# A change to a kernel

A Trainium2 kernel in raw Bass. Each change is traced through the code before it is run; then its result is given, and at the end why.

## The inputs

From the reference program:

~~~python
D_MODEL = 1024
BATCH = 1
SEQ = 2048
DEPTH = 1
CHUNK = 64
MEM_LEN = 256
D_CONV = 3 * D_MODEL // 8
CONV_K = 31
D_POOL = 3 * D_MODEL // 8
POOL_WINDOWS = (2, 4, 8, 16)
N_POOL_GROUPS = len(POOL_WINDOWS)
POOL_GROUP = D_POOL // N_POOL_GROUPS
D_MEM = D_MODEL - D_CONV - D_POOL
N_MEM_HEADS = 4
MEM_HEAD_DIM = D_MEM // N_MEM_HEADS
D_MIX = D_CONV + D_POOL + D_MEM
D_IN = 2 * D_CONV + D_POOL + D_MEM
D_FF = 11 * D_MODEL // 4
FFN_K = 3
LN_EPS = 1e-5
DEEPNORM_ALPHA = (2.0 * DEPTH) ** 0.25
DEEPNORM_BETA = (8.0 * DEPTH) ** -0.25
kernel_name = "hybrid_conv_pool_memxattn_deepnorm_encoder"
_drawn_inputs = setup_inputs
def setup_inputs(seed: int = 0) -> dict:
    key = jax.random.key(seed)
    ks = jax.random.split(key, 24)
    f32 = jnp.float32
    nrm = lambda k, shape, s: jax.random.normal(k, shape, f32) * s
    L = DEPTH
    return {
        "x": nrm(ks[0], (BATCH, SEQ, D_MODEL), 1.0),
        "mem": nrm(ks[1], (BATCH, MEM_LEN, D_MODEL), 1.0),
        "ln0_g": 1.0 + nrm(ks[2], (D_MODEL,), 0.02),
        "ln0_b": nrm(ks[3], (D_MODEL,), 0.02),
        "w_in": nrm(ks[4], (L, D_MODEL, D_IN), D_MODEL ** -0.5),
        "conv_w": nrm(ks[5], (L, CONV_K, D_CONV), CONV_K ** -0.5),
        "conv_b": nrm(ks[6], (L, D_CONV), 0.02),
        "conv_ln_g": 1.0 + nrm(ks[7], (L, D_CONV), 0.02),
        "conv_ln_b": nrm(ks[8], (L, D_CONV), 0.02),
        "pool_w": nrm(ks[9], (L, N_POOL_GROUPS, POOL_GROUP, POOL_GROUP), POOL_GROUP ** -0.5),
        "pool_scale": 1.0 + nrm(ks[10], (L, D_POOL), 0.1),
        "w_mk": nrm(ks[11], (L, D_MODEL, D_MEM), D_MODEL ** -0.5),
        "w_mv": nrm(ks[12], (L, D_MODEL, D_MEM), D_MODEL ** -0.5 * DEEPNORM_BETA),
        "w_out": nrm(ks[13], (L, D_MIX, D_MODEL), D_MIX ** -0.5 * DEEPNORM_BETA),
        "ln1_g": 1.0 + nrm(ks[14], (L, D_MODEL), 0.02),
        "ln1_b": nrm(ks[15], (L, D_MODEL), 0.02),
        "w_up": nrm(ks[16], (L, D_MODEL, 2 * D_FF), D_MODEL ** -0.5),
        "ffn_conv_w": nrm(ks[17], (L, FFN_K, 2 * D_FF), FFN_K ** -0.5),
        "ffn_conv_b": nrm(ks[18], (L, 2 * D_FF), 0.02),
        "w_down": nrm(ks[19], (L, D_FF, D_MODEL), D_FF ** -0.5 * DEEPNORM_BETA),
        "ln2_g": 1.0 + nrm(ks[20], (L, D_MODEL), 0.02),
        "ln2_b": nrm(ks[21], (L, D_MODEL), 0.02),
    }
def setup_inputs(seed=0):
    import zlib
    import numpy as np
    out = dict(_drawn_inputs(seed))
    spreads = {}
    factors = {'mem': 3.846,
     'ln0_g': 2.669,
     'ln0_b': 2.992,
     'conv_b': 7.414,
     'conv_ln_g': 40.429,
     'conv_ln_b': 44.094,
     'w_mk': 4.455,
     'w_mv': 3.731,
     'ln1_g': 2.757,
     'ln1_b': 2.748,
     'ffn_conv_b': 6.926,
     'ln2_g': 8.744,
     'ln2_b': 8.128}
    for name, (base, spread) in spreads.items():
        noise = np.random.default_rng([zlib.crc32(name.encode()), seed]).standard_normal(out[name].shape)
        drawn = base * np.exp(spread * noise) if base else spread * noise
        out[name] = __import__('jax').numpy.asarray(drawn.astype(out[name].dtype))
    for name, factor in factors.items():
        out[name] = (out[name] * factor).astype(out[name].dtype)
    return out
~~~

## The kernel

This version passes the check below. Parts that the changes do not touch are left out, as marked.

~~~python
import concourse.bass as bass
from concourse import mybir
from contextlib import ExitStack
F32 = mybir.dt.float32
F32R = mybir.dt.float32r
ACT = mybir.ActivationFunctionType
ALU = mybir.AluOpType
AX = mybir.AxisListType
P = 128
D = 1024
SEQ = 2048
KT = D // P
# ... lines 13 to 16 left out
HEADS = 4
# ... lines 18 to 21 left out
D_FF = 11 * D // 4
FFB = D_FF // P
# ... lines 24 to 26 left out
ALPHA = 2.0 ** 0.25
EPS = 1e-5
SCALE = HEAD_DIM ** -0.5
# ... lines 30 to 36 left out
def rstd_on_pool(pool, st, half, step):
    n = step[1]
    pool.tensor_tensor(st[:, 13:14], st[:, 13:14], half[:, 1:2], ALU.add).then_inc(step[0], 1)
    pool.wait_ge(step[0], n + 1)
    pool.tensor_tensor(st[:, 14:15], st[:, 13:14], half[:, 0:1], ALU.pow).then_inc(step[0], 1)
    pool.wait_ge(step[0], n + 2)
    step[1] = n + 2
    return pool.tensor_scalar(st[:, 15:16], st[:, 12:13], st[:, 14:15], -1.0, ALU.mult, ALU.mult)
# ... lines 45 to 52 left out
def input_phase(nc, a, x0_d, mix_d):
    CH = 512
    NCH = SEQ // CH
    TT = CH // P
    HALO = CONV_K - 1
    PH = max(POOL_WINDOWS)
    with ExitStack() as ctx:
        sb = lambda n, s, d=F32: ctx.enter_context(nc.sbuf_tensor(n, s, d))
# ... lines 61 to 64 left out
        xt_lo = sb("x0t_lo", [P, KT, CH], F32R)
        xs = sb("x_in", [P, 2, D])
# ... lines 67 to 72 left out
        g_b = sb("ln0_gb", [P, 2, D])
        cw = sb("conv_w", [P, CT, CONV_K])
        cb = sb("conv_b", [P, CT])
        ident = sb("ident0", [P, P])
        half = sb("rstd_consts0", [P, 2])
        st = sb("ln0_stats", [P, TT, 16])
# ... lines 79 to 83 left out
        x_loaded = [sem(f"x_loaded{i}") for i in range(2)]
        raw_loaded = [sem(f"win_loaded{i}") for i in range(2)]
        consts = sem("consts0")
        gb_loaded = sem("gb0_loaded")
# ... lines 88 to 90 left out
        ln_stats = sem("ln0_stats_done")
        ln_var = sem("ln0_var")
        half_ok = sem("half0_ok")
        pchain = sem("pool_chain0")
# ... lines 95 to 101 left out
        evac = sem("proj_evac")
# ... lines 103 to 108 left out
        block = ctx.enter_context(nc.Block())
# ... lines 110 to 117 left out
        def store_mix(sp, c):
            at = c * CH
            def rows(r, n):
# ... lines 121 to 128 left out
        def _(sp):
            load_x(sp, 0, 0)
            load_x(sp, 0, 1)
            sp.dma_start(g_b[:, 0, :], a["ln0_g"].rearrange("(o n) -> o n", o=1).to_broadcast((P, D))).then_inc(gb_loaded, 16)
            sp.dma_start(g_b[:, 1, :], a["ln0_b"].rearrange("(o n) -> o n", o=1).to_broadcast((P, D))).then_inc(gb_loaded, 16)
# ... lines 134 to 153 left out
        def _(pool):
            build_identity(nc, pool, ident, ident_ok)
            pool.memset(half[:, 0:1], -0.5).then_inc(half_ok, 1)
            pool.memset(half[:, 1:2], EPS).then_inc(half_ok, 1)
            pool.wait_ge(half_ok, 2)
            with pool.Fori(0, NCH) as c:
                step = [pchain, 0]
                for u in range(TT):
                    pool.wait_ge(ln_var, c * TT + u + 1)
                    rstd_on_pool(pool, st[:, u, :], half, step).then_inc(ln_stats, 1)
                pool.sem_clear(pchain)
        @block.tensor
        def _(pe):
            def chunk(c):
# ... lines 168 to 178 left out
                for n, j in enumerate(order):
                    if n >= 6:
                        pe.wait_ge(evac, c * JT + n - 5)
# ... lines 182 to 191 left out
        def _(act):
            def norm(c, u):
                act.wait_ge(ln_stats, c * TT + u + 1)
# ... lines 195 to 197 left out
                act.activation(x0[:, u, :], xs[:, u % 2, :], ACT.Identity, bias=st[:, u, 15:16], scale=st[:, u, 14:15]).then_inc(x0_norm, 1)
            def split_hi(c):
                for n in range(2 * TT):
                    u, b = n // 2, n % 2
                    act.wait_ge(tp_ready, 2 * TT * c + n + 1)
                    act.activation(xt_hi[:, 4 * b:4 * b + 4, u * P:(u + 1) * P], tp[:, b, :].rearrange("p (k t) -> p k t", k=4), ACT.Copy).then_inc(hi_done, 1)
            def evacuate(c):
                for n, j in enumerate(order):
                    act.wait_ge(proj, c * JT + n + 1)
                    src = wb[:, n % 6, :]
                    if j < CT:
                        ins = act.activation(vg[:, 0, j, 0:CH], src, ACT.Copy)
                    elif j < 2 * CT:
                        ins = act.activation(vg[:, 1, j - CT, 0:CH], src, ACT.Sigmoid)
                    elif j < 3 * CT:
                        ins = act.activation(pin[:, j - 2 * CT, PH:PH + CH], src, ACT.Copy)
                    else:
                        act.wait_ge(q_stored, 16 * c)
                        ins = act.activation(qb[:, j - 3 * CT, :], src, ACT.Copy)
                    ins.then_inc(evac, 1)
# ... lines 218 to 220 left out
            for k in range(KT):
                act.wait_ge(raw_loaded[k % 2], 16 * (k // 2 + 1))
                act.activation(w_hi[:, k, :], cp[:, k % 2, 0:D_IN], ACT.Copy).then_inc(win_hi, 1)
# ... lines 224 to 230 left out
        def _(dve):
            made = [0]
            def link(ins):
                made[0] += 1
                ins.then_inc(chain, 1)
                dve.wait_ge(chain, made[0])
            def reset():
                dve.sem_clear(chain)
                made[0] = 0
            def stats(c, u):
                dve.wait_ge(x_loaded[u % 2], 16 * (c * (TT // 2) + u // 2 + 1))
                dve.bn_stats(st[:, u, 0:6], xs[:, u % 2, 0:512])
                link(dve.bn_stats(st[:, u, 6:12], xs[:, u % 2, 512:1024]))
                dve.bn_aggr(st[:, u, 12:14], st[:, u, 0:12]).then_inc(ln_var, 1)
            def affine(c, u):
                dve.wait_ge(x0_norm, c * TT + u + 1)
                link(dve.tensor_tensor(x0[:, u, :], x0[:, u, :], g_b[:, 0, :], ALU.mult))
                dve.tensor_tensor(x0[:, u, :], x0[:, u, :], g_b[:, 1, :], ALU.add).then_inc(x0_ready, 1)
# ... lines 249 to 254 left out
            def split_lo(c):
                for n in range(2 * TT):
                    u, b = n // 2, n % 2
                    dve.wait_ge(hi_done, 2 * TT * c + n + 1)
                    part = (slice(None), slice(4 * b, 4 * b + 4), slice(u * P, (u + 1) * P))
                    dve.tensor_tensor(xt_lo[part], tp[:, b, :].rearrange("p (k t) -> p k t", k=4), xt_hi[part].bitcast(F32), ALU.subtract).then_inc(lo_done, 1)
            conv_of = lambda t: cp[:, 0, t * CH:(t + 1) * CH]
            def gate(c, t):
                dve.wait_ge(evac, c * JT + 2 * t + 2)
                link(dve.tensor_tensor(glu[:, t, HALO:HALO + CH], vg[:, 0, t, 0:CH], vg[:, 1, t, 0:CH], ALU.mult))
            def conv(tiles):
                at = made[0]
                n = len(tiles)
                for k in range(CONV_K):
                    for i, t in enumerate(tiles):
                        src = glu[:, t, k:k + CH]
                        if k == 0:
                            ins = dve.tensor_scalar(conv_of(t), src, cw[:, t, 0:1], cb[:, t:t + 1], ALU.mult, ALU.add)
                        else:
                            dve.wait_ge(chain, at + (k - 1) * n + i + 1)
                            ins = dve.scalar_tensor_tensor(out=conv_of(t), in0=src, scalar=cw[:, t, k:k + 1], in1=conv_of(t), op0=ALU.mult, op1=ALU.add)
                        if k < CONV_K - 1:
                            ins.then_inc(chain, 1)
                        else:
                            ins.then_inc(conv_done, 1)
                made[0] = at + (CONV_K - 1) * n
            def pool(c):
                s_a, s_b = vg[:, 0, :, :], vg[:, 1, :, :]
                L = PH + CH
                dve.wait_ge(evac, c * JT + 3 * CT)
# ... lines 285 to 320 left out
            dve.wait_ge(gb_loaded, 32)
# ... lines 322 to 336 left out
def mixing_phase(nc, a, x0_d, mix_d, x1_d):
    CH = 256
    NCH = SEQ // CH
    TT = CH // P
    MT = MEM // P
    with ExitStack() as ctx:
        sb = lambda n, s, d=F32: ctx.enter_context(nc.sbuf_tensor(n, s, d))
# ... lines 344 to 360 left out
        g_b = sb("ln1_gb", [P, 2, D])
# ... lines 362 to 368 left out
        ident = sb("ident1", [P, P])
        half = sb("rstd_consts1", [P, 2])
        st = sb("ln1_stats", [P, 2, 16])
# ... lines 372 to 393 left out
        x_loaded = [sem(f"x0_loaded{i}") for i in range(2)]
# ... lines 395 to 421 left out
        ln_stats = sem("ln1_stats_done")
        ln_var = sem("ln1_var")
        half_ok = sem("half1_ok")
        pchain = sem("pool_chain1")
        ln_norm = sem("ln1_norm")
# ... lines 427 to 429 left out
        block = ctx.enter_context(nc.Block())
# ... lines 431 to 450 left out
        def load_chunk(sp, c, s):
            sp.dma_start(mc[:, s, :, :], mix_d[:, bass.ds(c * CH, CH)].rearrange("(k p) s -> p k s", p=P)).then_inc(mc_loaded[s], 16)
        def store_x1(sp, c, u):
            sp.wait_ge(x1_ready, c * TT + u + 1)
            sp.dma_start(x1_d[bass.ds(c * CH + u * P, P), :], r1[:, u, :]).then_inc(x1_stored[u], 16)
        def load_x0(sp, c, u):
            if not (isinstance(c, int) and c == 0):
                sp.wait_ge(y_used, 2 * ((c - 1) * TT + u) + 2)
            sp.dma_start(xr[:, u, :], x0_d[bass.ds(c * CH + u * P, P), :]).then_inc(x_loaded[u], 16)
        @block.sync
        def _(sp):
# ... lines 462 to 464 left out
            sp.dma_start(g_b[:, 0, :], a["ln1_g"].rearrange("(o n) -> o n", o=1).to_broadcast((P, D))).then_inc(consts, 16)
            sp.dma_start(g_b[:, 1, :], a["ln1_b"].rearrange("(o n) -> o n", o=1).to_broadcast((P, D))).then_inc(consts, 16)
# ... lines 467 to 506 left out
        def _(pool):
            build_identity(nc, pool, ident, ident_ok)
            pool.memset(ones[:, :], 1.0 / D_CONV).then_inc(ident_ok, 1)
            pool.memset(half[:, 0:1], -0.5).then_inc(half_ok, 1)
            pool.memset(half[:, 1:2], EPS).then_inc(half_ok, 1)
            pool.wait_ge(half_ok, 2)
            with pool.Fori(0, NCH) as c:
                step = [pchain, 0]
                for u in range(TT):
                    pool.wait_ge(ln_var, c * TT + u + 1)
                    rstd_on_pool(pool, st[:, u, :], half, step).then_inc(ln_stats, 1)
                pool.sem_clear(pchain)
        @block.tensor
        def _(pe):
# ... lines 521 to 588 left out
            for ci in range(CT):
                for b in range(2):
                    n = 0
                    ds_ = fold_pairs[ci]
                    for di in ds_:
                        rows = (pw_hi[:, di, ci * P:(ci + 1) * P], pw_lo[:, di, ci * P:(ci + 1) * P])
# ... lines 595 to 624 left out
        def _(act):
            def query_hi(c, s):
                act.wait_ge(mc_loaded[s], 16 * (c // 2 + 1) if isinstance(c, int) else 8 * (c - s) + 16)
                act.wait_ge(s_ready, c * TT)
                act.activation(q_hi[:, :, :], mc[:, s, 2 * CT:KT, :], ACT.Copy).then_inc(q_h, 1)
            def pooled_hi(c, s):
                if not (isinstance(c, int) and c < 2):
                    act.wait_ge(y_ready, (c - 1) * 2 * TT)
                act.activation(mx_hi[:, s, CT:2 * CT, :], mc[:, s, CT:2 * CT, :], ACT.Copy).then_inc(p_h, 1)
            def exps(c, u):
                act.wait_ge(s_max, c * TT + u + 1)
                act.wait_ge(t_ready, 2 * TT * c)
                for h in range(HEADS):
                    last = act.activation(prob[:, u, h * MEM:(h + 1) * MEM], ps_s[:, h // 2, (h % 2) * MEM:(h % 2 + 1) * MEM], ACT.Exp,
                                          bias=sm[:, u, HEADS + h:HEADS + h + 1], scale=SCALE, accum_out=sm[:, u, 2 * HEADS + h:2 * HEADS + h + 1])
# ... lines 640 to 643 left out
            def deviation(c):
                act.wait_ge(c_var, c + 1)
                act.wait_ge(c_scl, c)
                act.activation(crs[:, :], ps_m[:, CH:2 * CH], ACT.Sqrt, bias=eps[:, :]).then_inc(c_std, 1)
            def swish(c, s):
# ... lines 649 to 653 left out
                act.activation(mx_hi[:, s, 0:CT, :], csq[:, :, :], ACT.Copy).then_inc(c_hi, 1)
            def turned_hi(c, u):
                for b in range(2):
# ... lines 657 to 659 left out
                    act.activation(pt_hi[:, 4 * b:4 * b + 4, u * P:(u + 1) * P], ps_t[:, b, :].rearrange("p (k t) -> p k t", k=4), ACT.Copy).then_inc(t_hi, 1)
            def attn_hi(c, s):
                act.wait_ge(o_ready, c + 1)
                act.activation(mx_hi[:, s, 2 * CT:KT, :], ps_o[:, :].rearrange("p (t s) -> p t s", t=QT), ACT.Copy).then_inc(o_hi, 1)
            def norm(c, u):
                act.wait_ge(ln_stats, c * TT + u + 1)
                act.activation(r1[:, u, :], r1[:, u, :], ACT.Identity, bias=st[:, u, 15:16], scale=st[:, u, 14:15]).then_inc(ln_norm, 1)
            act.wait_ge(land[0], 16)
            act.activation(memT_hi, r_memT, ACT.Copy).then_inc(prep_hi, 1)
            act.wait_ge(land[1], 16)
            act.activation(wk_hi, r_wk, ACT.Copy).then_inc(prep_hi, 1)
            act.wait_ge(land[2], 16)
            act.activation(wv_hi, r_wv, ACT.Copy).then_inc(prep_hi, 1)
            for k in range(KT):
                act.wait_ge(wo_land[k % 2], 16 * (k // 2 + 1))
                act.activation(wo_hi[:, k, :], r1[:, k % 2, :], ACT.Copy).then_inc(wo_h, 1)
# ... lines 676 to 689 left out
            act.activation(pw_hi, r_pw, ACT.Copy).then_inc(prep_hi, 1)
            for n in range(2 * CT):
# ... lines 692 to 694 left out
                act.activation(wo_hi[:, CT + ci, b * 512:(b + 1) * 512], src, ACT.Copy).then_inc(fold_hi, 1)
# ... lines 696 to 724 left out
        def _(dve):
            made = [0]
            def link(ins):
                made[0] += 1
                ins.then_inc(chain, 1)
                dve.wait_ge(chain, made[0])
            def reset():
                dve.sem_clear(chain)
                made[0] = 0
            def query_lo(c, s):
# ... lines 735 to 737 left out
                dve.tensor_tensor(csum[:, 0, :], csum[:, 0, :], mc[:, s, 2, :], ALU.add).then_inc(c_sum, 1)
# ... lines 739 to 741 left out
            def maxima(c, u):
                dve.wait_ge(s_ready, c * TT + u + 1)
                link(dve.tensor_reduce(sm[:, u, 0:HEADS], ps_s[:, :, :].rearrange("p t (h m) -> p (t h) m", m=MEM), AX.X, ALU.max))
                dve.tensor_scalar(sm[:, u, HEADS:2 * HEADS], sm[:, u, 0:HEADS], -SCALE, None, ALU.mult).then_inc(s_max, 1)
            def normalise(c, u):
                dve.wait_ge(s_exp, c * TT + u + 1)
                link(dve.reciprocal(sm[:, u, 3 * HEADS:4 * HEADS], sm[:, u, 2 * HEADS:3 * HEADS]))
                for h in range(HEADS):
                    v = prob[:, u, h * MEM:(h + 1) * MEM]
                    last = dve.tensor_scalar(v, v, sm[:, u, 3 * HEADS + h:3 * HEADS + h + 1], None, ALU.mult)
                last.then_inc(s_norm, 1)
# ... lines 753 to 756 left out
            def square_sum(c):
                dve.wait_ge(c_sq, c + 1)
                link(dve.tensor_tensor(csum[:, 1, :], csq[:, 0, :], csq[:, 1, :], ALU.add))
                dve.tensor_tensor(csum[:, 1, :], csum[:, 1, :], csq[:, 2, :], ALU.add).then_inc(c_sum2, 1)
            def scale_conv(c, s):
# ... lines 762 to 764 left out
                dve.tensor_tensor(mc[:, s, 0:CT, :], mc[:, s, 0:CT, :], rstd, ALU.mult).then_inc(c_scl, 1)
# ... lines 766 to 768 left out
            def turned_lo(c, u):
                for b in range(2):
                    dve.wait_ge(t_hi, 2 * (c * TT + u) + b + 1)
                    part = (slice(None), slice(4 * b, 4 * b + 4), slice(u * P, (u + 1) * P))
                    dve.tensor_tensor(pt_lo[part], ps_t[:, b, :].rearrange("p (k t) -> p k t", k=4), pt_hi[part].bitcast(F32), ALU.subtract).then_inc(t_lo, 1)
# ... lines 774 to 776 left out
            def residual(c, n):
                u, b = n // 2, n % 2
                cols = slice(b * 512, (b + 1) * 512)
                if b == 0:
                    dve.wait_ge(x_loaded[u], 16 * (c + 1))
                    dve.wait_ge(x1_stored[u], 16 * c)
                dve.wait_ge(y_ready, 2 * TT * c + n + 1)
                dve.scalar_tensor_tensor(out=r1[:, u, cols], in0=xr[:, u, cols], scalar=ALPHA, in1=ps_y[:, b, :], op0=ALU.mult, op1=ALU.add).then_inc(y_used, 1)
            def statistics(c, u):
                dve.wait_ge(y_used, 2 * (c * TT + u) + 2)
                dve.bn_stats(st[:, u, 0:6], r1[:, u, 0:512])
                link(dve.bn_stats(st[:, u, 6:12], r1[:, u, 512:1024]))
                dve.bn_aggr(st[:, u, 12:14], st[:, u, 0:12]).then_inc(ln_var, 1)
            def affine(c, u):
                dve.wait_ge(ln_norm, c * TT + u + 1)
                link(dve.tensor_tensor(r1[:, u, :], r1[:, u, :], g_b[:, 0, :], ALU.mult))
                dve.tensor_tensor(r1[:, u, :], r1[:, u, :], g_b[:, 1, :], ALU.add).then_inc(x1_ready, 1)
# ... lines 794 to 797 left out
            for n, (lo, raw, hi) in enumerate(((memT_lo, r_memT, memT_hi), (wk_lo, r_wk, wk_hi), (wv_lo, r_wv, wv_hi))):
# ... lines 799 to 819 left out
            for t in range(CT):
                last = dve.tensor_scalar(r_pw[:, t, :], r_pw[:, t, :], psc[:, t:t + 1], None, ALU.mult)
# ... lines 822 to 824 left out
            for n in range(2 * CT):
# ... lines 826 to 828 left out
                part = (slice(None), CT + ci, slice(b * 512, (b + 1) * 512))
                dve.tensor_tensor(wo_lo[part], src, wo_hi[part].bitcast(F32), ALU.subtract).then_inc(fold_lo, 1)
            def chunk(c, s, before, before2, after=True):
                maxima(c, 0)
                deviations(c, s)
                if before2 is not None:
                    affine(before2, 1)
                normalise(c, 0)
                if before is not None:
                    residual(before, 0)
# ... lines 839 to 842 left out
                normalise(c, 1)
                if before is not None:
                    residual(before, 1)
                    statistics(before, 0)
                turned_lo(c, 0)
                scale_conv(c, s)
                if before is not None:
                    affine(before, 0)
                    residual(before, 2)
# ... lines 852 to 854 left out
                if before is not None:
                    residual(before, 3)
                    statistics(before, 1)
# ... lines 858 to 862 left out
            reset()
            with dve.Fori(1, NCH // 2 - 1) as h:
# ... lines 865 to 867 left out
                reset()
            chunk(NCH - 2, 0, NCH - 3, NCH - 4)
            chunk(NCH - 1, 1, NCH - 2, NCH - 3, after=False)
            affine(NCH - 2, 1)
            residual(NCH - 1, 0)
            residual(NCH - 1, 1)
            statistics(NCH - 1, 0)
            residual(NCH - 1, 2)
            affine(NCH - 1, 0)
            residual(NCH - 1, 3)
            statistics(NCH - 1, 1)
            affine(NCH - 1, 1)
def ffn_phase(nc, a, x1_d, out):
    HT = SEQ // 2
    NT = HT // P
    NC = HT // 512
    with ExitStack() as ctx:
        sb = lambda n, s, d=F32: ctx.enter_context(nc.sbuf_tensor(n, s, d))
# ... lines 886 to 892 stand in the diff
        wg_lo = sb("wgate_lo", [P, KT, P], F32R)
        wv_hi = sb("wvalue_hi", [P, KT, P], F32R)
        wv_lo = sb("wvalue_lo", [P, KT, P], F32R)
        wd_hi = sb("wdown_hi", [P, D], F32R)
        wd_lo = sb("wdown_lo", [P, D], F32R)
        h_hi = sb("hidden_hi", [P, HT], F32R)
        h_lo = sb("hidden_lo", [P, HT], F32R)
        ub_tail = sb("up_tail", [P, 2])
        ub = sb("up_out", [P, 2, 2 + HT])
        cv = sb("up_conv", [P, 2, HT])
        carry = sb("up_carry", [P, 2, FFB, 2])
        fw = sb("ffn_conv_w", [P, 2, FFB, 3])
        fb = sb("ffn_conv_b", [P, 2, FFB])
# ... lines 906 to 912 stand in the diff
        gb_loaded = sem("gb2_loaded")
        ident_ok = sem("ident2_ok")
        x_loaded = [sem(f"x1_loaded{i}") for i in range(2)]
        x_scaled = sem("x1_scaled")
        tp_ready = sem("x1t_psum")
        xhi = sem("x1t_hi_done")
        xlo = sem("x1t_lo_done")
        raw_loaded = [sem(f"ffn_w_loaded{i}") for i in range(3)]
        whi = [sem(f"ffn_w_hi{i}") for i in range(3)]
        wlo = [sem(f"ffn_w_lo{i}") for i in range(3)]
        up_done = sem("up_done")
        evac = [sem("gate_evac"), sem("value_evac")]
        tap0 = [sem("gate_tap0"), sem("value_tap0")]
# ... lines 926 to 932 left out
        down_free = sem("down_free")
        own = sem("act_own")
        ln_stats = sem("ln2_stats_done")
        ln_var = sem("ln2_var")
        half_ok = sem("half2_ok")
        pchain = sem("pool_chain2")
        ln_norm = sem("ln2_norm")
        out_ready = sem("out_ready")
        out_stored = sem("out_stored")
        zeroed = sem("carry_zeroed")
        chain = sem("dve_chain2")
        block = ctx.enter_context(nc.Block())
        GATE, VALUE, DOWN = 0, 1, 2
        @block.sync
        def _(sp):
            def load_w(s, i, which):
                sp.wait_ge(wlo[which], s)
                if which == DOWN:
                    src = a["w_down"][bass.ds(i * P, P), :]
                else:
                    src = a["w_up"][bass.ds((which * FFB + i) * P, P), :]
                sp.dma_start(raw[:, which, :], src).then_inc(raw_loaded[which], 16)
            sp.dma_start(fw[:, :, :, :], a["ffn_conv_w"]).then_inc(consts, 16)
# ... lines 956 to 975 stand in the diff
            build_identity(nc, pool, ident, ident_ok)
# ... lines 977 to 999 stand in the diff
                which, b = n // 2, n % 2
                w_hi, w_lo = ((wg_hi, wg_lo), (wv_hi, wv_lo))[which]
                if b == 0:
                    pe.wait_ge(wlo[which], s + 1)
                    pe.wait_ge(evac[which], s)
                tok = slice(b * 512, (b + 1) * 512)
                for k in range(KT):
                    for i, (w, x) in enumerate(exact_parts(w_hi[:, k, :], w_lo[:, k, :], xt_hi[:, k, tok], xt_lo[:, k, tok])):
                        last = pe.matmul(ps_u[:, which, tok], w, x, start=(k == 0 and i == 0), stop=(k == KT - 1 and i == 2))
                last.then_inc(up_done, 1)
            def down(s, t):
                if t == 0:
                    pe.wait_ge(hlo, s + 1)
                    pe.wait_ge(wlo[DOWN], s + 1)
                pe.wait_ge(down_free, NT * s + t + 1)
                tok = slice(t * P, (t + 1) * P)
                for b in range(2):
                    cols = slice(b * 512, (b + 1) * 512)
                    for i, (w, x) in enumerate(exact_parts(h_hi[:, tok], h_lo[:, tok], wd_hi[:, cols], wd_lo[:, cols])):
# ... lines 1019 to 1030 stand in the diff
                        down(s - 1, t)
                    up(s, 2)
                    for t in (3, 4):
                        down(s - 1, t)
                    up(s, 3)
                    for t in (5, 6, 7):
                        down(s - 1, t)
                for t in range(NT):
                    down(hf * FFB + FFB - 1, t)
        @block.scalar
        def _(act):
# ... lines 1042 to 1048 stand in the diff
                    dst = wv_hi[:, :, :].rearrange("p k c -> p (k c)")
                else:
                    act.wait_ge(down_done, NT * s)
                    dst = wd_hi[:, :]
                act.activation(dst, raw[:, which, :], ACT.Copy).then_inc(whi[which], 1)
            def evacuate(s, i, which):
                act.wait_ge(up_done, 4 * s + 2 * which + 2)
                act.wait_ge(conv_done[which], s)
                act.wait_ge(hlo, s)
                act.activation(ub[:, which, 2:2 + HT], ps_u[:, which, :], ACT.Copy).then_inc(evac[which], 1)
                past = carry[:, which, bass.ds(i, 1), :].rearrange("p a b -> p (a b)")
                act.activation(ub[:, which, 0:2], past, ACT.Copy).then_inc(own, 1)
                act.wait_ge(own, 1)
                act.activation(ub_tail[:, :], ub[:, which, HT:HT + 2], ACT.Copy).then_inc(own, 1)
                act.wait_ge(own, 2)
                act.activation(past, ub_tail[:, :], ACT.Copy)
                act.activation(cv[:, which, :], ub[:, which, 0:HT], ACT.Identity, scale=fw[:, which, bass.ds(i, 1), 0], bias=fb[:, which, bass.ds(i, 1)]).then_inc(tap0[which], 1)
                act.sem_clear(own)
            def silu(s):
                act.wait_ge(conv_done[GATE], s + 1)
                act.activation(cv[:, GATE, :], cv[:, GATE, :], ACT.Silu).then_inc(silu_done, 1)
            def hidden_hi(s):
                act.wait_ge(h_mul, s + 1)
                act.wait_ge(down_done, NT * s)
# ... lines 1073 to 1079 stand in the diff
                act.activation(wg_hi[:, :, :].rearrange("p k c -> p (k c)"), raw[:, GATE, :], ACT.Copy).then_inc(whi[GATE], 1)
                weights_hi(s0, VALUE)
                for t in range(NT):
# ... lines 1083 to 1116 stand in the diff
            def link(ins):
                made[0] += 1
                ins.then_inc(chain, 1)
                dve.wait_ge(chain, made[0])
            def reset():
                dve.wait_ge(chain, made[0])
                dve.sem_clear(chain)
                made[0] = 0
            def weights_lo(s, which):
                dve.wait_ge(whi[which], s + 1)
                lo, hi = ((wg_lo, wg_hi), (wv_lo, wv_hi), (wd_lo, wd_hi))[which]
                if which == DOWN:
                    lo, hi = lo[:, :], hi[:, :]
                else:
                    lo, hi = lo[:, :, :].rearrange("p k c -> p (k c)"), hi[:, :, :].rearrange("p k c -> p (k c)")
                dve.tensor_tensor(lo, raw[:, which, :], hi.bitcast(F32), ALU.subtract).then_inc(wlo[which], 1)
            def conv(s, i, which):
                dve.wait_ge(tap0[which], s + 1)
                link(dve.scalar_tensor_tensor(out=cv[:, which, :], in0=ub[:, which, 1:1 + HT], scalar=fw[:, which, bass.ds(i, 1), 1],
                                              in1=cv[:, which, :], op0=ALU.mult, op1=ALU.add))
                dve.scalar_tensor_tensor(out=cv[:, which, :], in0=ub[:, which, 2:2 + HT], scalar=fw[:, which, bass.ds(i, 1), 2],
                                         in1=cv[:, which, :], op0=ALU.mult, op1=ALU.add).then_inc(conv_done[which], 1)
            def product(s):
                dve.wait_ge(silu_done, s + 1)
                dve.wait_ge(conv_done[VALUE], s + 1)
                dve.tensor_tensor(cv[:, GATE, :], cv[:, GATE, :], cv[:, VALUE, :], ALU.mult).then_inc(h_mul, 1)
# ... lines 1143 to 1154 stand in the diff
                for t in range(NT):
# ... lines 1156 to 1209 stand in the diff
    x1_d = nc.dram_tensor("x1_scratch", (SEQ, D), F32).ap()
    input_phase(nc, a, x0_d, mix_d)
    mixing_phase(nc, a, x0_d, mix_d, x1_d)
    ffn_phase(nc, a, x1_d, out)
def kernel(**inputs):
    import numpy as np
    import concourse.bacc as bacc
    from concourse.bass_utils import run_bass_kernel_spmd
    i = {n: np.asarray(v) for n, v in inputs.items()}
    def by_partition(v, tiles):
        return np.ascontiguousarray(np.moveaxis(v.reshape(tiles, P, *v.shape[1:]), 0, 1))
    laid = {
        "x": i["x"][0],
        "memT": i["mem"][0].T,
# ... lines 1224 to 1233 left out
        "w_up": i["w_up"][0].reshape(KT, P, 2 * FFB, P).transpose(2, 1, 0, 3).reshape(2 * FFB * P, D),
        "ffn_conv_w": by_partition(i["ffn_conv_w"][0].T, 2 * FFB).reshape(P, 2, FFB, 3),
        "ffn_conv_b": by_partition(i["ffn_conv_b"][0], 2 * FFB).reshape(P, 2, FFB),
# ... lines 1237 to 1245 left out
    out = nc.dram_tensor("out_x", (SEQ, D), F32, kind="ExternalOutput").ap()
    build(nc, a, out)
    r = run_bass_kernel_spmd(nc, [arrays], core_ids=[0])
    return r.results[0]["out_x"].reshape(1, SEQ, D)
~~~

## The check

Each version is built for the chip and then run in the instruction-level simulator with its race detector on. The run must end, and the outputs must be finite and agree with the reference within bounds. A version can fail by a data race, a semaphore race, a deadlock, NaN or inf, wrong values, a read of memory that it has not written, or a refusal by the build. The simulator fills memory that was never written with NaN and refuses most reads of bytes that still belong to an earlier tile. The race detector takes semaphore waits and drains, with what follows from them, as order. Queue order serves between TensorE's matmuls and transposes, except in the row-tile case below; on another engine it does not order a compute instruction's write after an earlier compute instruction's read, whatever the distance. It also counts as data races, when nothing orders them, two engines on one PSUM bank and 32-partition quadrant, reads included; two matmuls from different row tiles of one tiling mode into one bank and quadrant; and two Pool instructions in which different Q7 cores both read or both write the same 16 partitions, the cores being counted from each operand's start partition. A wait on an engine's compute instruction covers its earlier compute instructions. Most reads of SBUF or PSUM bytes last written under another tensor's name are refused, padding included.

## Change 1, to the kernel above

~~~diff
--- before.py
+++ after.py
@@ -886,7 +886,7 @@
         sem = lambda n: ctx.enter_context(nc.semaphore(n))
         xt_hi = sb("x1t_hi", [P, KT, HT], F32R)
         xt_lo = sb("x1t_lo", [P, KT, HT], F32R)
-        res = sb("residual", [P, NT, D])
+        res = sb("residual", [P, 2, NT, D])
         xs = sb("x1_in", [P, 2, D])
         raw = sb("ffn_w_raw", [P, 3, D])
         wg_hi = sb("wgate_hi", [P, KT, P], F32R)
@@ -906,7 +906,7 @@
         g_b = sb("ln2_gb", [P, 2, D])
         ident = sb("ident2", [P, P])
         half = sb("rstd_consts2", [P, 2])
-        st = sb("ln2_stats", [P, NT, 16])
+        st = sb("ln2_stats", [P, 2, 16])
         ps_u = ctx.enter_context(nc.psum_tensor("up_ps", [P, 2, HT], F32))
         ps_d = ctx.enter_context(nc.psum_tensor("down_ps", [P, 2, D], F32))
         consts = sem("consts2")
@@ -956,20 +956,29 @@
             sp.dma_start(fb[:, :, :], a["ffn_conv_b"]).then_inc(consts, 16)
             for n, v in enumerate((a["ln2_g"], a["ln2_b"])):
                 sp.dma_start(g_b[:, n, :], v.rearrange("(o n) -> o n", o=1).to_broadcast((P, D))).then_inc(gb_loaded, 16)
-            with sp.Fori(0, 2) as hf:
-                load_w(hf * FFB, 0, GATE)
-                load_w(hf * FFB, 0, VALUE)
-                rows = [sp.snap(hf * HT + t * P) for t in range(NT)]
+            def store(hf, t):
+                at = hf * HT + t * P
+                sp.wait_ge(out_ready, hf * NT + t + 1)
+                sp.dma_start(out[bass.ds(at, P), :], res[:, hf, bass.ds(t, 1), :].rearrange("p a b -> p (a b)")).then_inc(out_stored, 16)
+            for hf in range(2):
+                s0 = hf * FFB
+                load_w(s0, 0, GATE)
+                load_w(s0, 0, VALUE)
                 for t in range(NT):
                     sp.wait_ge(x_scaled, hf * NT + max(t - 1, 0))
-                    sp.dma_start(xs[:, t % 2, :], x1_d[bass.ds(rows[t], P), :]).then_inc(x_loaded[t % 2], 16)
-                load_w(hf * FFB, 0, DOWN)
-                with sp.Fori(1, FFB) as i:
+                    sp.dma_start(xs[:, t % 2, :], x1_d[hf * HT + t * P:hf * HT + (t + 1) * P, :]).then_inc(x_loaded[t % 2], 16)
+                load_w(s0, 0, DOWN)
+                early = hf * NT
+                if early:
+                    with sp.Fori(1, early + 1) as i:
+                        for which in (GATE, VALUE, DOWN):
+                            load_w(s0 + i, i, which)
+                        store(hf - 1, i - 1)
+                with sp.Fori(early + 1, FFB) as i:
                     for which in (GATE, VALUE, DOWN):
-                        load_w(hf * FFB + i, i, which)
-                for t in range(NT):
-                    sp.wait_ge(out_ready, hf * NT + t + 1)
-                    sp.dma_start(out[bass.ds(hf * HT + t * P, P), :], res[:, t, :]).then_inc(out_stored, 16)
+                        load_w(s0 + i, i, which)
+            for t in range(NT):
+                store(1, t)
             sp.wait_ge(out_stored, 16 * 2 * NT)
         @block.gpsimd
         def _(pool):
@@ -977,23 +986,26 @@
             pool.memset(half[:, 0:1], -0.5).then_inc(half_ok, 1)
             pool.memset(half[:, 1:2], EPS).then_inc(half_ok, 1)
             pool.wait_ge(half_ok, 2)
-            with pool.Fori(0, 2) as c:
-                step = [pchain, 0]
-                for u in range(NT):
-                    pool.wait_ge(ln_var, c * NT + u + 1)
-                    rstd_on_pool(pool, st[:, u, :], half, step).then_inc(ln_stats, 1)
-                pool.sem_clear(pchain)
+            for first, slots in ((0, (0, 0)), (NT, (0, 1))):
+                with pool.Fori(0, NT // 2) as c:
+                    step = [pchain, 0]
+                    for n, slot in enumerate(slots):
+                        pool.wait_ge(ln_var, first + c * 2 + n + 1)
+                        rstd_on_pool(pool, st[:, slot, :], half, step).then_inc(ln_stats, 1)
+                    pool.sem_clear(pchain)
         @block.tensor
         def _(pe):
             def turn(hf):
+                pe.wait_ge(evac[GATE], hf * FFB)
+                pe.wait_ge(evac[VALUE], hf * FFB)
                 for t in range(NT):
                     pe.wait_ge(x_loaded[t % 2], 16 * (hf * (NT // 2) + t // 2 + 1))
                     for b in range(2):
-                        if t > 0:
-                            pe.wait_ge(xlo, 2 * (hf * NT + t) + b - 1)
+                        if t > 1:
+                            pe.wait_ge(xlo, 2 * (hf * NT + t) + b - 3)
                         for i in range(4):
                             k = 4 * b + i
-                            last = pe.transpose(ps_u[:, 0, b * 512 + i * P:b * 512 + (i + 1) * P], xs[:, t % 2, k * P:(k + 1) * P], ident[:, :])
+                            last = pe.transpose(ps_u[:, t % 2, b * 512 + i * P:b * 512 + (i + 1) * P], xs[:, t % 2, k * P:(k + 1) * P], ident[:, :])
                         last.then_inc(tp_ready, 1)
                 pe.wait_ge(xlo, 2 * NT * (hf + 1))
             def up(s, n):
@@ -1019,12 +1031,12 @@
                         last = pe.matmul(ps_d[:, t % 2, cols], w, x, start=(i == 0), stop=(i == 2))
                 last.then_inc(down_done, 1)
             pe.wait_ge(ident_ok, 2)
-            with pe.Fori(0, 2) as hf:
+            for hf in range(2):
                 turn(hf)
                 for n in range(4):
                     up(hf * FFB, n)
                 with pe.Fori(1, FFB) as i:
-                    s = hf * FFB + i
+                    s = i + hf * FFB
                     for n in (0, 1):
                         up(s, n)
                     for t in (0, 1, 2):
@@ -1042,7 +1054,7 @@
             def weights_hi(s, which):
                 act.wait_ge(raw_loaded[which], 16 * (s + 1))
                 if which == GATE:
-                    act.wait_ge(up_done, 4 * s - 2 if not isinstance(s, int) else max(4 * s - 2, 0))
+                    act.wait_ge(up_done, 4 * s - 2)
                     dst = wg_hi[:, :, :].rearrange("p k c -> p (k c)")
                 elif which == VALUE:
                     act.wait_ge(up_done, 4 * s)
@@ -1073,7 +1085,25 @@
                 act.activation(h_hi[:, :], cv[:, GATE, :], ACT.Copy).then_inc(hhi, 1)
             act.wait_ge(consts, 32)
             act.wait_ge(zeroed, 1)
-            with act.Fori(0, 2) as hf:
+            def normalise(hf, t, slot, n):
+                act.wait_ge(ln_stats, n + 1)
+                act.activation(res[:, hf, t, :], res[:, hf, t, :], ACT.Identity, bias=st[:, slot, 15:16], scale=st[:, slot, 14:15]).then_inc(ln_norm, 1)
+            def block(s, i, more=True, finish=None):
+                evacuate(s, i, GATE)
+                if finish is not None:
+                    act.wait_ge(ln_stats, finish + 1)
+                if more:
+                    weights_hi(s + 1, GATE)
+                if finish is not None:
+                    tile = res[:, 0, bass.ds(finish, 1), :].rearrange("p a b -> p (a b)")
+                    act.activation(tile, tile, ACT.Identity, bias=st[:, 0, 15:16], scale=st[:, 0, 14:15]).then_inc(ln_norm, 1)
+                silu(s)
+                evacuate(s, i, VALUE)
+                if more:
+                    weights_hi(s + 1, VALUE)
+                weights_hi(s, DOWN)
+                hidden_hi(s)
+            for hf in range(2):
                 s0 = hf * FFB
                 act.wait_ge(raw_loaded[GATE], 16 * (s0 + 1))
                 act.wait_ge(up_done, 4 * s0)
@@ -1083,34 +1113,18 @@
                     for b in range(2):
                         act.wait_ge(tp_ready, 2 * (hf * NT + t) + b + 1)
                         act.activation(xt_hi[:, 4 * b:4 * b + 4, t * P:(t + 1) * P],
-                                       ps_u[:, 0, b * 512:(b + 1) * 512].rearrange("p (k t) -> p k t", k=4), ACT.Copy).then_inc(xhi, 1)
-                    act.wait_ge(out_stored, 16 * NT * hf)
-                    act.activation(res[:, t, :], xs[:, t % 2, :], ACT.Copy, scale=ALPHA).then_inc(x_scaled, 1)
-                def block_end(s):
-                    weights_hi(s, DOWN)
-                    hidden_hi(s)
-                evacuate(s0, 0, GATE)
-                weights_hi(s0 + 1, GATE)
-                silu(s0)
-                evacuate(s0, 0, VALUE)
-                weights_hi(s0 + 1, VALUE)
-                block_end(s0)
-                with act.Fori(1, FFB - 1) as i:
-                    s = hf * FFB + i
-                    evacuate(s, i, GATE)
-                    weights_hi(s + 1, GATE)
-                    silu(s)
-                    evacuate(s, i, VALUE)
-                    weights_hi(s + 1, VALUE)
-                    block_end(s)
-                s = s0 + FFB - 1
-                evacuate(s, FFB - 1, GATE)
-                silu(s)
-                evacuate(s, FFB - 1, VALUE)
-                block_end(s)
-                for t in range(NT):
-                    act.wait_ge(ln_stats, hf * NT + t + 1)
-                    act.activation(res[:, t, :], res[:, t, :], ACT.Identity, bias=st[:, t, 15:16], scale=st[:, t, 14:15]).then_inc(ln_norm, 1)
+                                       ps_u[:, t % 2, b * 512:(b + 1) * 512].rearrange("p (k t) -> p k t", k=4), ACT.Copy).then_inc(xhi, 1)
+                    act.activation(res[:, hf, t, :], xs[:, t % 2, :], ACT.Copy, scale=ALPHA).then_inc(x_scaled, 1)
+                block(s0, 0)
+                early = hf * NT
+                if early:
+                    with act.Fori(1, early + 1) as i:
+                        block(i + s0, i, finish=i - 1)
+                with act.Fori(early + 1, FFB - 1) as i:
+                    block(i + s0, i)
+                block(s0 + FFB - 1, FFB - 1, more=False)
+            for t in range(NT):
+                normalise(1, t, t % 2, NT + t)
         @block.vector
         def _(dve):
             made = [0]
@@ -1143,12 +1157,42 @@
             def hidden_lo(s):
                 dve.wait_ge(hhi, s + 1)
                 dve.tensor_tensor(h_lo[:, :], cv[:, GATE, :], h_hi[:, :].bitcast(F32), ALU.subtract).then_inc(hlo, 1)
-            def add(s, t):
+            def add(hf, s, t):
                 dve.wait_ge(down_done, NT * s + t + 1)
-                dve.tensor_tensor(res[:, t, :], res[:, t, :], ps_d[:, t % 2, :], ALU.add).then_inc(down_free, 1)
+                dve.tensor_tensor(res[:, hf, t, :], res[:, hf, t, :], ps_d[:, t % 2, :], ALU.add).then_inc(down_free, 1)
             dve.memset(carry[:, :, :, :], 0.0).then_inc(zeroed, 1)
             dve.memset(st[:, 0, 0:2], 0.0).then_inc(down_free, 2)
-            with dve.Fori(0, 2) as hf:
+            def statistics(tile, slot):
+                dve.bn_stats(st[:, slot, 0:6], tile[:, 0:512])
+                link(dve.bn_stats(st[:, slot, 6:12], tile[:, 512:1024]))
+                dve.bn_aggr(st[:, slot, 12:14], st[:, slot, 0:12]).then_inc(ln_var, 1)
+            def affine(tile, n):
+                dve.wait_ge(ln_norm, n + 1)
+                link(dve.tensor_tensor(tile, tile, g_b[:, 0, :], ALU.mult))
+                dve.tensor_tensor(tile, tile, g_b[:, 1, :], ALU.add).then_inc(out_ready, 1)
+            def finish_before(s, i):
+                conv(s - 1, i - 1, VALUE)
+                product(s - 1)
+                weights_lo(s, VALUE)
+                weights_lo(s - 1, DOWN)
+                hidden_lo(s - 1)
+            def block(hf, s, i, more=True, finish=None):
+                finish_before(s, i)
+                for t in (0, 1, 2):
+                    add(hf, s - 1, t)
+                if finish is not None:
+                    tile = res[:, 0, bass.ds(finish, 1), :].rearrange("p a b -> p (a b)")
+                    statistics(tile, 0)
+                conv(s, i, GATE)
+                if more:
+                    weights_lo(s + 1, GATE)
+                for t in (3, 4):
+                    add(hf, s - 1, t)
+                if finish is not None:
+                    affine(tile, finish)
+                for t in (5, 6, 7):
+                    add(hf, s - 1, t)
+            for hf in range(2):
                 s0 = hf * FFB
                 weights_lo(s0, GATE)
                 weights_lo(s0, VALUE)
@@ -1156,54 +1200,39 @@
                     for b in range(2):
                         dve.wait_ge(xhi, 2 * (hf * NT + t) + b + 1)
                         part = (slice(None), slice(4 * b, 4 * b + 4), slice(t * P, (t + 1) * P))
-                        dve.tensor_tensor(xt_lo[part], ps_u[:, 0, b * 512:(b + 1) * 512].rearrange("p (k t) -> p k t", k=4),
+                        dve.tensor_tensor(xt_lo[part], ps_u[:, t % 2, b * 512:(b + 1) * 512].rearrange("p (k t) -> p k t", k=4),
                                           xt_hi[part].bitcast(F32), ALU.subtract).then_inc(xlo, 1)
                 dve.wait_ge(x_scaled, NT * (hf + 1))
                 conv(s0, 0, GATE)
                 weights_lo(s0 + 1, GATE)
                 reset()
-                def finish_before(s, i):
-                    conv(s - 1, i - 1, VALUE)
-                    product(s - 1)
-                    weights_lo(s, VALUE)
-                    weights_lo(s - 1, DOWN)
-                    hidden_lo(s - 1)
-                with dve.Fori(1, FFB - 1) as i:
-                    s = hf * FFB + i
-                    finish_before(s, i)
-                    for t in (0, 1, 2):
-                        add(s - 1, t)
-                    conv(s, i, GATE)
-                    weights_lo(s + 1, GATE)
-                    for t in (3, 4, 5, 6, 7):
-                        add(s - 1, t)
+                early = hf * NT
+                if early:
+                    dve.wait_ge(down_free, NT * FFB + 2)
+                    dve.wait_ge(gb_loaded, 32)
+                    with dve.Fori(1, early + 1) as i:
+                        block(hf, i + s0, i, finish=i - 1)
+                        reset()
+                with dve.Fori(early + 1, FFB - 1) as i:
+                    block(hf, i + s0, i)
                     reset()
                 s = s0 + FFB - 1
-                finish_before(s, FFB - 1)
-                for t in (0, 1, 2):
-                    add(s - 1, t)
-                conv(s, FFB - 1, GATE)
-                for t in (3, 4, 5, 6, 7):
-                    add(s - 1, t)
+                block(hf, s, FFB - 1, more=False)
                 conv(s, FFB - 1, VALUE)
                 product(s)
                 weights_lo(s, DOWN)
                 hidden_lo(s)
-                def affine(t):
-                    dve.wait_ge(ln_norm, hf * NT + t + 1)
-                    link(dve.tensor_tensor(res[:, t, :], res[:, t, :], g_b[:, 0, :], ALU.mult))
-                    dve.tensor_tensor(res[:, t, :], res[:, t, :], g_b[:, 1, :], ALU.add).then_inc(out_ready, 1)
-                dve.wait_ge(gb_loaded, 32)
-                for t in range(NT):
-                    add(s, t)
-                    dve.wait_ge(down_free, NT * (s + 1) + t - NT + 3)
-                    dve.bn_stats(st[:, t, 0:6], res[:, t, 0:512])
-                    link(dve.bn_stats(st[:, t, 6:12], res[:, t, 512:1024]))
-                    dve.bn_aggr(st[:, t, 12:14], st[:, t, 0:12]).then_inc(ln_var, 1)
-                    if t > 0:
-                        affine(t - 1)
-                affine(NT - 1)
-                reset()
+                if hf == 0:
+                    for t in range(NT):
+                        add(hf, s, t)
+                    reset()
+            for t in range(NT):
+                add(1, s, t)
+                dve.wait_ge(down_free, NT * s + t + 3)
+                statistics(res[:, 1, t, :], t % 2)
+                if t > 0:
+                    affine(res[:, 1, t - 1, :], NT + t - 1)
+            affine(res[:, 1, NT - 1, :], 2 * NT - 1)
 def build(nc, a, out):
     x0_d = nc.dram_tensor("x0_scratch", (SEQ, D), F32).ap()
     mix_d = nc.dram_tensor("mix_scratch", (D, SEQ), F32).ap()
~~~

### Trace

1. The diff in order.
 - `res` becomes [P, 2, NT, D] and `st` [P, 2, 16].
 - SP: the half loop is unrolled. Half 0's stores move into half 1's weight loop, through `store(hf - 1, i - 1)`, over `out_ready`, `out_stored`, `raw`.
 - Pool: two loops, slots (0, 0) then (0, 1) of `st`, on `ln_var`, `ln_stats`, `pchain`.
 - PE: `turn` waits on `evac` and alternates `ps_u[:, t % 2]`. The `xlo` wait moves back by two.
 - ACT: `weights_hi` wait simplified; new `normalise` and `block(..., finish)`; the `out_stored` wait before writing `res` is gone.
 - DVE: new `statistics`, `affine`, `block` with `finish`; half 0's layer norm runs inside half 1's blocks 1 to 8.

2. Space, in bytes per partition. `xt_hi` and `xt_lo` take 65536, `res` 65536, `xs` 8192, `raw` 12288, six weight tiles 24576, `h_hi` and `h_lo` 8192, `ub` 8208, `cv` 8192, `g_b` 8192. That is 208912. The small ones are `ub_tail` 8, `carry` 352, `fw` 528, `fb` 176, `ident` 512, `half` 8, `st` 128: 1712. The total is 210624. The Trainium skill's SBUF page gives about 208 KiB usable, so about 2,200 bytes remain. It fits, and PSUM stays at 8 KiB + 8 KiB, eight banks.

3. Transposes into two PSUM slots. Does tile t overwrite tile t-2 before its readers finish? Tile 2, b=0 in half 0 waits `xlo` for 4+0-3 = 1, the subtraction of tile 0, b=0. That subtraction waited on `xhi`, so the ACT read is over too. Tile 7, b=1 waits 14+1-3 = 12, which is tile 5, b=1. For half 1, tiles 0 and 1 lean on `pe.wait_ge(evac[GATE], hf * FFB)` and the VALUE twin, 22 each, which is every evacuation of half 0. Both slots are free by then. Tile t in slot t % 2 uses two banks, and tile t+1 uses two others.

4. `xs` reuse. The load of tile t waits `x_scaled` at hf*8 + max(t-1, 0), the scaling of tile t-2. ACT scales after waiting for both `tp_ready` of that tile, so the transposes have read it. For half 1, tiles 0 and 1 wait 8, all of half 0. Ordered.

5. `res` without the `out_stored` wait. Half 1 writes `res[:, 1]` while half 0's stores read `res[:, 0]`: separate bytes. `add` in half 1 follows `dve.wait_ge(x_scaled, NT * (hf + 1))`. No overlap is found.

6. Half 0 run through. SP has `early = 0`, so its loop is `Fori(1, 22)`, loading s = 1..21 without stores. ACT and DVE do block 0, blocks 1..20, and block 21 with `more=False`. `weights_hi(1, GATE)` waits `up_done` 2, and gate rows of s=0 are ups 1 and 2, so the simplified constant is right. DVE then adds s=21's eight tiles; `down_free` reaches 2 + 176 = 178. Before the early loop DVE waits `NT * FFB + 2` = 178, which agrees and also orders the initial memset of `st[:, 0, 0:2]` before `bn_stats`. Half 0 ends normally.

7. Half 1 start. SP loads GATE, VALUE and DOWN for s = 22. PE turns the tiles and runs `up(22, n)`. ACT's `block(22, 0)` calls `weights_hi(23, GATE)` and `weights_hi(23, VALUE)`, and DVE calls `weights_lo(23, GATE)`. These need load s = 23, which SP issues at i = 1 before any store: `wlo[GATE]` and `wlo[VALUE]` must reach 23, which the lows of s = 22 give. Fine so far.

8. SP trip i = 1 in full. It issues `load_w(23, 1, GATE)`, VALUE, then DOWN, which waits `wlo[DOWN]` >= 23. That is `weights_lo(s - 1, DOWN)` with s - 1 = 22, in `finish_before(23, 1)` of DVE's block 1. ACT's `weights_hi(22, DOWN)` in block 0 supplies its `whi`. So SP passes and reaches `store(0, 0)`, which does `sp.wait_ge(out_ready, hf * NT + t + 1)`, i.e. `out_ready` >= 1. Load s = 24 belongs to trip i = 2, behind that wait in SP's stream. Loads of GATE issued so far number 22 + 1 + 1 = 24, so `raw_loaded[GATE]` can be at most 384.

9. Who raises `out_ready` to 1? Only `affine(tile, 0)`, in DVE's block with s = 23, i = 1, finish = 0. The order there is `finish_before(23, 1)`, adds 0 to 2, `statistics(tile, 0)`, `conv(23, 1, GATE)`, then `weights_lo(s + 1, GATE)`, adds 3 and 4, and only then `affine`. `weights_lo(24, GATE)` begins with `dve.wait_ge(whi[which], s + 1)`, so `whi[GATE]` >= 25.

10. Does ACT supply that? ACT's block s = 23 runs `evacuate(23, 1, GATE)`, then `act.wait_ge(ln_stats, finish + 1)`, i.e. 1, which Pool meets after DVE's `ln_var`. Then comes `weights_hi(24, GATE)`, beginning `act.wait_ge(raw_loaded[which], 16 * (s + 1))` = 400. Only 384 can have arrived. The normalisation that raises `ln_norm` to 1 follows this call, so `affine(tile, 0)` lacks its input too.

11. Could another path break the ring? GATE loads are issued only through `load_w`: two placements before the loops for each half, and the loop bodies. No load of s = 24 precedes `store(0, 0)`. SP's instructions are a single stream, and its waits are taken on the sequencer before dispatch, per the Trainium skill's DMA page. So SP waits for `out_ready`, DVE for `whi[GATE]`, ACT for `raw_loaded[GATE]`, and that one for SP. The cycle has no timing in it and closes on every schedule.

12. Remaining places, briefly. Pool's `ln_var` waits are 1..8, then 8 + 2c + n + 1 up to 16, matching ACT's `normalise` counts. Slot 0 reuse in the early loop: the next `bn_stats` follows `affine`'s wait on `ln_norm`, which follows ACT's read of columns 14 and 15. In the tail, slot t % 2 is rewritten at t after `affine(t - 2)` was issued at t - 1, behind `ln_norm`. These come after the stuck point and do not alter it.

13. Weighing. Half 0 and the start of half 1 show no unordered access, the space fits, and no illegal operand appears. The fault met first, and certain, is the ring at block 1 of half 1: SP holds back load 24 for a store whose data lies behind load 24 on both ACT and DVE. The forecast is that the run stops there with four engines' work unfinished.

Verdict before the run: it deadlocks (chance of passing: 3 in 100).

### Result

The version deadlocked.

~~~text
DeadlockException: Deadlock detected!
simulate(): machine quiescent with 21 timeline(s) still parked — deadlock:
  core 0 I-3863: parked on SemWait { wait: SyncWait { sync_type: semaphore, id: 225, ant_name: Some("ln2_var"), wait_mode: sem_ge_reg, wait_value: None, wait_reg: Some("Pool_tmp_3860") }, receive_overhead_ns: 35 }
  core 0 I-4682: parked on SemWait { wait: SyncWait { sync_type: semaphore, id: 222, ant_name: Some("down_free"), wait_mode: sem_ge_reg, wait_value: None, wait_reg: Some("PE_tmp_4679") }, receive_overhead_ns: 29 }
[cut]
~~~

## Trying a fix

Steps 8 to 11 found it. The visible rows are downstream: Pool on `ln2_var` awaits the next statistics, and PE on `down_free` needs 182 at `down(22, 5)` but has 181, because DVE waits for load 24. The message is cut before any SP row.

~~~diff
--- before.py
+++ after.py
@@ -971,9 +971,11 @@
                 early = hf * NT
                 if early:
-                    with sp.Fori(1, early + 1) as i:
+                    for which in (GATE, VALUE, DOWN):
+                        load_w(s0 + 1, 1, which)
+                    with sp.Fori(2, early + 2) as i:
                         for which in (GATE, VALUE, DOWN):
                             load_w(s0 + i, i, which)
-                        store(hf - 1, i - 1)
-                with sp.Fori(early + 1, FFB) as i:
+                        store(hf - 1, i - 2)
+                with sp.Fori(early + 2 if early else 1, FFB) as i:
                     for which in (GATE, VALUE, DOWN):
                         load_w(s0 + i, i, which)
~~~

Load 24 now precedes `store(0, 0)`, so block 1 can reach `affine`; every later store likewise waits for the block before its trip. Trips 2 to 9 store tiles 0 to 7, and loads still cover 1 to 21 once each. `out_stored` still ends at 256, and space is unchanged. The risk is a race in the early or tail layer norm that the stop hid; the slot-0 chain through `ln_norm` looks ordered. Chance of passing: 88 in 100.

The patched version passed the check.

The run confirms, in the simulator only, since the patched version was not run on a chip, that the ring is gone and that the early and tail layer norms hid no second fault which the check reports. The patch cures the fault and adds no wait. Each store of half 0 is issued one trip later, with the loads of the next block ahead of it; the eight stores stay inside half 1's weight loop.

## Why change 1 failed

A queue may wait for a result only after it has issued every load of its own that the result's producers need first. The change moved half 0's stores among the loads; the earlier kernel stored only after all loads of its half. A chip would hang too (not run): the ring holds on every schedule, and the Trainium skill's page on debugging hangs names unsatisfiable waits as a cause.

The trace in hindsight. Steps 8 to 10 decided it. Step 11 miscounts: one GATE load, `load_w(s0, 0, GATE)`, stands before the loops of each half, not two; its conclusion holds. Another false phrase is in step 13: "four engines' work unfinished". Five engines are stuck: SP, ACT and DVE in the ring by the code, and PE and Pool by the message. The passing run of the patched version bears out, for the simulator only, that the space fits and that the alternating `ps_u` slots, the reuse of `xs` and the `st` slots of step 12 are ordered. No step rested on left-out lines.

To carry over. When a store that waits on a late result is moved into the loop that also issues prefetch loads, check which load index the producers of that result need first, and whether that load stands behind the store in the same queue.
